# Moving the expert sub-key transposes from the down-projection loop to the start of the final norm

A Trainium2 kernel in raw Bass, reviewed for correctness before it was run.

## The reference

~~~python
import jax, jax.numpy as jnp
from jax import lax
import numpy as np
import math
D_MODEL = 1024
BATCH = 1
SEQ = 256
DEPTH = 1
ATT_HEADS = 8
ATT_KV_HEADS = 2
ATT_HEAD_DIM = 64
ATT_GROUP = ATT_HEADS // ATT_KV_HEADS
WINDOW = 128
ATT_BLOCK = 128
RET_HEADS = 4
RET_KEY_DIM = 128
RET_VAL_DIM = 256
RET_CHUNK = 128
D_FF = -(-8 * D_MODEL // (3 * 256)) * 256
EPS = 1e-6
ATT_Q_W = ATT_HEADS * ATT_HEAD_DIM
ATT_KV_W = ATT_KV_HEADS * ATT_HEAD_DIM
RET_QK_W = RET_HEADS * RET_KEY_DIM
RET_V_W = RET_HEADS * RET_VAL_DIM
IN_WIDTHS = (ATT_Q_W, ATT_KV_W, ATT_KV_W, RET_QK_W, RET_QK_W, RET_V_W, RET_V_W, D_MODEL, D_MODEL)
D_IN = sum(IN_WIDTHS)
def rms_norm(x, g):
    xf = x.astype(jnp.float32)
    y = xf * lax.rsqrt(jnp.mean(xf * xf, axis=-1, keepdims=True) + EPS) * g.astype(jnp.float32)
    return y.astype(x.dtype)
def alibi_slopes(n_heads):
    return jnp.exp2(-8.0 * (jnp.arange(n_heads, dtype=jnp.float32) + 1.0) / n_heads)
def sliding_window_attention(q, k, v, sinks):
    b, s, _, hd = q.shape
    nb = s // ATT_BLOCK
    f32 = jnp.float32
    qb = q.astype(f32).reshape(b, nb, ATT_BLOCK, ATT_KV_HEADS, ATT_GROUP, hd) * (hd ** -0.5)
    def band(t):
        tp = jnp.pad(t.astype(f32), ((0, 0), (ATT_BLOCK, 0), (0, 0), (0, 0)))
        prev = tp[:, :s].reshape(b, nb, ATT_BLOCK, ATT_KV_HEADS, hd)
        cur = tp[:, ATT_BLOCK:].reshape(b, nb, ATT_BLOCK, ATT_KV_HEADS, hd)
        return jnp.concatenate([prev, cur], axis=2)
    kb, vb = band(k), band(v)
    i = jnp.arange(ATT_BLOCK)[:, None]
    j = jnp.arange(2 * ATT_BLOCK)[None, :]
    dist = i + ATT_BLOCK - j
    key_pos = jnp.arange(nb)[:, None, None] * ATT_BLOCK - ATT_BLOCK + j[None]
    valid = (dist >= 0) & (dist < WINDOW) & (key_pos >= 0)
    slopes = alibi_slopes(ATT_HEADS).reshape(ATT_KV_HEADS, ATT_GROUP)
    scores = jnp.einsum('bnikgd,bnjkd->bnkgij', qb, kb) - slopes[:, :, None, None] * dist.astype(f32)
    scores = jnp.where(valid[None, :, None, None], scores, -jnp.inf)
    sink = jnp.broadcast_to(sinks.astype(f32).reshape(ATT_KV_HEADS, ATT_GROUP)[None, None, :, :, None, None],
                            scores.shape[:-1] + (1,))
    probs = jax.nn.softmax(jnp.concatenate([scores, sink], axis=-1), axis=-1)[..., :-1]
    out = jnp.einsum('bnkgij,bnjkd->bnikgd', probs, vb)
    return out.reshape(b, s, ATT_Q_W)
def retention_chunkwise(q, k, v):
    b, s, h, dk = q.shape
    dv = v.shape[-1]
    nc = s // RET_CHUNK
    f32 = jnp.float32
    log_g = jnp.log(1.0 - jnp.exp2(-5.0 - jnp.arange(h, dtype=f32)))
    idx = jnp.arange(RET_CHUNK, dtype=f32)
    diff = idx[:, None] - idx[None, :]
    decay_intra = jnp.where(diff >= 0, jnp.exp(log_g[:, None, None] * jnp.maximum(diff, 0.0)), 0.0)
    decay_q = jnp.exp(log_g[:, None] * (idx + 1.0)).T[None, :, :, None]
    decay_k = jnp.exp(log_g[:, None] * (RET_CHUNK - 1.0 - idx)).T[None, :, :, None]
    decay_chunk = jnp.exp(log_g * RET_CHUNK)[None, :, None, None]
    def to_chunks(t):
        return t.astype(f32).reshape(b, nc, RET_CHUNK, h, t.shape[-1]).transpose(1, 0, 2, 3, 4)
    qc, kc, vc = to_chunks(q), to_chunks(k * (dk ** -0.5)), to_chunks(v)
    def step(state, inp):
        qi, ki, vi = inp
        scores = jnp.einsum('bihd,bjhd->bhij', qi, ki) * decay_intra
        o = jnp.einsum('bhij,bjhv->bihv', scores, vi)
        o = o + jnp.einsum('bihd,bhdv->bihv', qi, state) * decay_q
        state = decay_chunk * state + jnp.einsum('bjhd,bjhv->bhdv', ki * decay_k, vi)
        return state, o
    state0 = jnp.zeros((b, h, dk, dv), f32)
    _, o = lax.scan(step, state0, (qc, kc, vc))
    return o.transpose(1, 0, 2, 3, 4).reshape(b, s, h, dv)
def head_group_norm(o, gain):
    b, s, h, dv = o.shape
    mu = jnp.mean(o, axis=-1, keepdims=True)
    var = jnp.mean(jnp.square(o - mu), axis=-1, keepdims=True)
    return ((o - mu) * lax.rsqrt(var + EPS)).reshape(b, s, h * dv) * gain.astype(jnp.float32)
def first_inputs(seed: int = 0) -> dict:
    key = jax.random.key(seed)
    ks = jax.random.split(key, 16)
    f32 = jnp.float32
    def w(k, shape, fan_in):
        return jax.random.normal(k, shape, f32) * (fan_in ** -0.5)
    return {
        "x": jax.random.normal(ks[0], (BATCH, SEQ, D_MODEL), f32),
        "norm_mix": 1.0 + 0.02 * jax.random.normal(ks[1], (DEPTH, D_MODEL), f32),
        "w_in": w(ks[2], (DEPTH, D_MODEL, D_IN), D_MODEL),
        "att_sinks": 0.5 * jax.random.normal(ks[3], (DEPTH, ATT_HEADS), f32),
        "ret_gn_gain": 1.0 + 0.02 * jax.random.normal(ks[4], (DEPTH, RET_V_W), f32),
        "w_att_o": w(ks[5], (DEPTH, ATT_Q_W, D_MODEL), ATT_Q_W),
        "w_ret_o": w(ks[6], (DEPTH, RET_V_W, D_MODEL), RET_V_W),
        "w_out": w(ks[7], (DEPTH, D_MODEL, D_MODEL), D_MODEL),
        "norm_ffn": 1.0 + 0.02 * jax.random.normal(ks[8], (DEPTH, D_MODEL), f32),
        "w_gate": w(ks[9], (DEPTH, D_MODEL, D_FF), D_MODEL),
        "w_up": w(ks[10], (DEPTH, D_MODEL, D_FF), D_MODEL),
        "w_down": w(ks[11], (DEPTH, D_FF, D_MODEL), D_FF),
        "final_norm": 1.0 + 0.02 * jax.random.normal(ks[12], (D_MODEL,), f32),
    }
def first_block(x, norm_mix, w_in, att_sinks, ret_gn_gain, w_att_o, w_ret_o, w_out,
              norm_ffn, w_gate, w_up, w_down, final_norm):
    b, s, _ = x.shape
    offsets = [int(o) for o in np.cumsum(IN_WIDTHS)[:-1]]
    for l in range(DEPTH):
        h = rms_norm(x, norm_mix[l])
        proj = h @ w_in[l]
        aq, ak, av, rq, rk, rv, rg, ga, gr = jnp.split(proj, offsets, axis=-1)
        att = sliding_window_attention(
            aq.reshape(b, s, ATT_HEADS, ATT_HEAD_DIM),
            ak.reshape(b, s, ATT_KV_HEADS, ATT_HEAD_DIM),
            av.reshape(b, s, ATT_KV_HEADS, ATT_HEAD_DIM),
            att_sinks[l]).astype(x.dtype)
        ret = retention_chunkwise(
            rq.reshape(b, s, RET_HEADS, RET_KEY_DIM),
            rk.reshape(b, s, RET_HEADS, RET_KEY_DIM),
            rv.reshape(b, s, RET_HEADS, RET_VAL_DIM))
        ret = head_group_norm(ret, ret_gn_gain[l]).astype(x.dtype) * jax.nn.silu(rg)
        merged = jax.nn.sigmoid(ga) * (att @ w_att_o[l]) + jax.nn.sigmoid(gr) * (ret @ w_ret_o[l])
        x = x + merged @ w_out[l]
        h = rms_norm(x, norm_ffn[l])
        x = x + (jax.nn.silu(h @ w_gate[l]) * (h @ w_up[l])) @ w_down[l]
    return rms_norm(x, final_norm)
CHUNK = 64
MIX_A_WIDTH = D_MODEL // 2
MIX_B_WIDTH = D_MODEL - MIX_A_WIDTH
A_GROUPS = 8
A_GROUP_DIM = MIX_A_WIDTH // A_GROUPS
A_BLOCK = 128
B_HEADS = 8
B_HEAD_DIM = MIX_B_WIDTH // B_HEADS
B_LEFT_CHUNKS = 8
B_BAND = (B_LEFT_CHUNKS + 1) * CHUNK
REL_CLIP = 128
PEER_HEADS = 8
PEER_NKEYS = 128
PEER_EXPERTS = PEER_NKEYS * PEER_NKEYS
PEER_QDIM = 256
PEER_HALF = PEER_QDIM // 2
PEER_TOPK = 16
PEER_TOKEN_BLOCK = 128
IN_COLS = 2 * MIX_A_WIDTH + 3 * MIX_B_WIDTH
NEG_INF = -1e30
def rms_norm_2(x, g):
    xf = x.astype(jnp.float32)
    y = xf * lax.rsqrt(jnp.mean(xf * xf, axis=-1, keepdims=True) + EPS)
    return (y * g.astype(jnp.float32)).astype(x.dtype)
def gmlp_spatial_gating(u, v, norm_g, w_s, b_s):
    bsz, s, _ = u.shape
    u = jax.nn.gelu(u)
    v = rms_norm_2(jax.nn.gelu(v), norm_g)
    nblk = s // A_BLOCK
    v = v.reshape(bsz, nblk, A_BLOCK, A_GROUPS, A_GROUP_DIM)
    pos = jnp.arange(A_BLOCK)
    mask = (pos[None, :] // CHUNK) <= (pos[:, None] // CHUNK)
    w = jnp.where(mask[None], w_s, jnp.zeros_like(w_s)).astype(v.dtype)
    sp = jnp.einsum('gij,bnjgc->bnigc', w, v) + b_s.T.astype(v.dtype)[None, None, :, :, None]
    return u * sp.reshape(bsz, s, MIX_A_WIDTH)
def banded_chunk_attention(q, k, v, q_g, k_g, rel_bias):
    bsz, s, _ = q.shape
    nc = s // CHUNK
    pad = B_LEFT_CHUNKS * CHUNK
    q = rms_norm_2(q.reshape(bsz, nc, CHUNK, B_HEADS, B_HEAD_DIM), q_g)
    k = rms_norm_2(k.reshape(bsz, s, B_HEADS, B_HEAD_DIM), k_g)
    v = v.reshape(bsz, s, B_HEADS, B_HEAD_DIM)
    padw = ((0, 0), (pad, 0), (0, 0), (0, 0))
    kp = jnp.pad(k, padw).reshape(bsz, nc + B_LEFT_CHUNKS, CHUNK, B_HEADS, B_HEAD_DIM)
    vp = jnp.pad(v, padw).reshape(bsz, nc + B_LEFT_CHUNKS, CHUNK, B_HEADS, B_HEAD_DIM)
    band_idx = jnp.arange(nc)[:, None] + jnp.arange(B_LEFT_CHUNKS + 1)[None, :]
    kb = kp[:, band_idx].reshape(bsz, nc, B_BAND, B_HEADS, B_HEAD_DIM)
    vb = vp[:, band_idx].reshape(bsz, nc, B_BAND, B_HEADS, B_HEAD_DIM)
    scores = jnp.einsum('bcihd,bcjhd->bhcij', q, kb).astype(jnp.float32) * (B_HEAD_DIM ** -0.5)
    qi = jnp.arange(CHUNK)[:, None] + pad
    kj = jnp.arange(B_BAND)[None, :]
    rel_idx = jnp.clip(qi - kj, -REL_CLIP, REL_CLIP) + REL_CLIP
    bias = rel_bias.astype(jnp.float32)[:, rel_idx]
    valid = kj >= (pad - jnp.arange(nc)[:, None] * CHUNK)
    scores = scores + bias[None, :, None]
    scores = jnp.where(valid[None, None, :, None, :], scores, NEG_INF)
    p = jax.nn.softmax(scores, axis=-1).astype(v.dtype)
    out = jnp.einsum('bhcij,bcjhd->bcihd', p, vb)
    return out.reshape(bsz, s, MIX_B_WIDTH)
def peer_ffn(x, w_query, sub_keys, expert_u, expert_v):
    bsz, s, d = x.shape
    tokens = x.reshape(-1, PEER_TOKEN_BLOCK, d)
    def block(xb):
        q = (xb @ w_query).reshape(PEER_TOKEN_BLOCK, PEER_HEADS, 2, PEER_HALF)
        sc = jnp.einsum('thpd,hpkd->thpk', q, sub_keys).astype(jnp.float32)
        s_top, i_top = lax.top_k(sc, PEER_TOPK)
        cand = s_top[:, :, 0, :, None] + s_top[:, :, 1, None, :]
        cand_idx = i_top[:, :, 0, :, None] * PEER_NKEYS + i_top[:, :, 1, None, :]
        cand = cand.reshape(PEER_TOKEN_BLOCK, PEER_HEADS, PEER_TOPK * PEER_TOPK)
        cand_idx = cand_idx.reshape(PEER_TOKEN_BLOCK, PEER_HEADS, PEER_TOPK * PEER_TOPK)
        best, pos = lax.top_k(cand, PEER_TOPK)
        eidx = jnp.take_along_axis(cand_idx, pos, axis=-1)
        g = jax.nn.softmax(best, axis=-1)
        u = jnp.take(expert_u, eidx, axis=0)
        h = jax.nn.gelu(jnp.einsum('thkd,td->thk', u, xb))
        vv = jnp.take(expert_v, eidx, axis=0)
        return jnp.einsum('thk,thkd->td', (g * h.astype(jnp.float32)).astype(xb.dtype), vv)
    return lax.map(block, tokens).reshape(bsz, s, d)
def second_inputs(seed: int = 0) -> dict:
    key = jax.random.key(seed)
    ks = jax.random.split(key, 16)
    f32 = jnp.float32
    nrm = lambda k, shape, sc: jax.random.normal(k, shape, f32) * sc
    return {
        "x": nrm(ks[0], (BATCH, SEQ, D_MODEL), 1.0),
        "ln_mix_g": 1.0 + nrm(ks[1], (DEPTH, D_MODEL), 0.02),
        "w_in": nrm(ks[2], (DEPTH, D_MODEL, IN_COLS), D_MODEL ** -0.5),
        "gmlp_norm_g": 1.0 + nrm(ks[3], (DEPTH, MIX_A_WIDTH), 0.02),
        "gmlp_w_s": nrm(ks[4], (DEPTH, A_GROUPS, A_BLOCK, A_BLOCK), A_BLOCK ** -0.5),
        "gmlp_b_s": 1.0 + nrm(ks[5], (DEPTH, A_GROUPS, A_BLOCK), 0.1),
        "q_norm_g": 1.0 + nrm(ks[6], (DEPTH, B_HEAD_DIM), 0.02),
        "k_norm_g": 1.0 + nrm(ks[7], (DEPTH, B_HEAD_DIM), 0.02),
        "rel_bias": nrm(ks[8], (DEPTH, B_HEADS, 2 * REL_CLIP + 1), 0.1),
        "w_out": nrm(ks[9], (DEPTH, D_MODEL, D_MODEL), D_MODEL ** -0.5),
        "ln_ffn_g": 1.0 + nrm(ks[10], (DEPTH, D_MODEL), 0.02),
        "peer_w_query": nrm(ks[11], (DEPTH, D_MODEL, PEER_HEADS * PEER_QDIM), D_MODEL ** -0.5),
        "peer_sub_keys": nrm(ks[12], (DEPTH, PEER_HEADS, 2, PEER_NKEYS, PEER_HALF), PEER_HALF ** -0.5),
        "peer_u": nrm(ks[13], (DEPTH, PEER_EXPERTS, D_MODEL), D_MODEL ** -0.5),
        "peer_v": nrm(ks[14], (DEPTH, PEER_EXPERTS, D_MODEL), 0.1),
    }
def second_block(x, ln_mix_g, w_in, gmlp_norm_g, gmlp_w_s, gmlp_b_s, q_norm_g, k_norm_g, rel_bias,
              w_out, ln_ffn_g, peer_w_query, peer_sub_keys, peer_u, peer_v):
    a0, a1 = MIX_A_WIDTH, 2 * MIX_A_WIDTH
    q0, k0, v0 = a1, a1 + MIX_B_WIDTH, a1 + 2 * MIX_B_WIDTH
    for l in range(DEPTH):
        xn = rms_norm_2(x, ln_mix_g[l])
        proj = xn @ w_in[l]
        a_out = gmlp_spatial_gating(proj[..., :a0], proj[..., a0:a1],
                                    gmlp_norm_g[l], gmlp_w_s[l], gmlp_b_s[l])
        b_out = banded_chunk_attention(proj[..., q0:k0], proj[..., k0:v0], proj[..., v0:],
                                       q_norm_g[l], k_norm_g[l], rel_bias[l])
        x = x + jnp.concatenate([a_out, b_out], axis=-1) @ w_out[l]
        x = x + peer_ffn(rms_norm_2(x, ln_ffn_g[l]), peer_w_query[l], peer_sub_keys[l],
                         peer_u[l], peer_v[l])
    return x
def setup_inputs(seed=0):
    out = dict(first_inputs(seed))
    for name, value in second_inputs(seed + 1).items():
        if name != "x":
            out[name + "_2"] = value
    return out
def reference(
    x, norm_mix, w_in, att_sinks, ret_gn_gain, w_att_o, w_ret_o, w_out, norm_ffn, w_gate, w_up,
    w_down, final_norm, ln_mix_g_2, w_in_2, gmlp_norm_g_2, gmlp_w_s_2, gmlp_b_s_2, q_norm_g_2,
    k_norm_g_2, rel_bias_2, w_out_2, ln_ffn_g_2, peer_w_query_2, peer_sub_keys_2, peer_u_2,
    peer_v_2,
):
    x = first_block(
        x, norm_mix, w_in, att_sinks, ret_gn_gain, w_att_o, w_ret_o, w_out, norm_ffn, w_gate,
        w_up, w_down, final_norm,
    )
    return second_block(
        x, ln_mix_g_2, w_in_2, gmlp_norm_g_2, gmlp_w_s_2, gmlp_b_s_2, q_norm_g_2, k_norm_g_2,
        rel_bias_2, w_out_2, ln_ffn_g_2, peer_w_query_2, peer_sub_keys_2, peer_u_2, peer_v_2,
    )
_drawn_inputs = setup_inputs
def setup_inputs(seed=0):
    import zlib
    import numpy as np
    out = dict(_drawn_inputs(seed))
    spreads = {}
    factors = {'norm_mix': 3.041,
     'att_sinks': 9.862,
     'ret_gn_gain': 6.869,
     'norm_ffn': 3.694,
     'ln_mix_g_2': 3.991,
     'gmlp_norm_g_2': 20.04,
     'q_norm_g_2': 8.0,
     'k_norm_g_2': 8.0,
     'rel_bias_2': 22.477,
     'ln_ffn_g_2': 64.0,
     'gmlp_b_s_2': 3.485}
    for name, (base, spread) in spreads.items():
        noise = np.random.default_rng([zlib.crc32(name.encode()), seed]).standard_normal(out[name].shape)
        drawn = base * np.exp(spread * noise) if base else spread * noise
        out[name] = __import__('jax').numpy.asarray(drawn.astype(out[name].dtype))
    for name, factor in factors.items():
        out[name] = (out[name] * factor).astype(out[name].dtype)
    return out
~~~

## The kernel before

This version passed the check below.

Parts that the change does not touch are left out, as marked.

~~~python
import math
from contextlib import ExitStack
import concourse.bass as bass
from concourse import mybir
def two_block_kernel(
    nc, x, norm_mix, w_in, att_sinks, ret_gn_gain, w_att_o, w_ret_o, w_out, norm_ffn, w_gate, w_up, w_down,
    final_norm, ln_mix_g_2, w_in_2, gmlp_norm_g_2, gmlp_w_s_2, gmlp_b_s_2, q_norm_g_2, k_norm_g_2, rel_bias_2,
    w_out_2, ln_ffn_g_2, peer_w_query_2, peer_sub_keys_2, peer_u_2, peer_v_2, out,
):
    f32, f32r, u32 = mybir.dt.float32, mybir.dt.float32r, mybir.dt.uint32
    ALU, ACT, AX = mybir.AluOpType, mybir.ActivationFunctionType, mybir.AxisListType
    ds = bass.ds
    P = 128
    S, D = x.shape[1], x.shape[2]
    TB = S // P
    KD = D // P
    EPS = 1e-6
    MASKED = -1e30
    HEADS, KV_HEADS, HD = 8, 2, 64
    GROUP = HEADS // KV_HEADS
    RH, RK, RV = 4, 128, 256
    FF = w_gate.shape[2]
    IN2 = w_in_2.shape[2]
    HALF = D // 2
    NKEYS, TOPK, PEER_HEADS = 128, 16, 8
    HP = 2 * PEER_HEADS
    REL = rel_bias_2.shape[2]
    CHUNK = 512
    AQ, AK, AV, RQ, RKO, RVO = 0, 512, 640, 768, 1280, 1792
    RG, GA, GR = 2816, 3840, 4864
# ... lines 31 to 33 left out
    RET_SCALE = RK ** -0.5
    HD_SCALE = HD ** -0.5
    C_IN, C_ATT, C_RET, C_OUT, C_FF, C_DOWN, C_IN2, C_OUT2, C_QUERY, C_END = 0, 12, 14, 16, 18, 29, 40, 45, 47, 51
    N_FF = FF // 256
# ... lines 38 to 44 left out
    TR = numbered(("norm1", 4), ("gains", 1), ("ws", 2), ("q_att", 4), ("k_att", 1), ("ret_qk", 4), ("p_att", 6),
                  ("att", 2), ("ret", 4), ("merged", 4), ("norm2", 4), ("ff", 11), ("keys", 4), ("norm3", 4),
                  ("qk_band", 8), ("p_band", 6), ("mixed", 4), ("norm4", 4), ("query", 8))
    SPLIT = numbered(("norm1", 4), ("att", 2), ("ret", 4), ("merged", 4), ("norm2", 4), ("ff", 11), ("norm3", 4), ("mixed", 4), ("norm4", 4))
    MM = numbered(("s_att", 6), ("ret_s", 4), ("o_att", 2), ("ret_state", 2), ("ret_o", 4),
                  ("s_band", 6), ("gate", 2), ("o_band", 2), ("peer_s", 8))
    RS = numbered(("norm1", 2), ("ret", 1), ("norm2", 2), ("final", 4), ("band", 1), ("gate", 1), ("norm4", 2))
    NORM = numbered(("norm1", 1), ("norm2", 1), ("norm3", 1), ("norm4", 1))
    SCORE_JOBS = [(0, 0, 4), (0, 4, 4), (1, 0, 2), (1, 2, 2), (1, 4, 2), (1, 6, 2)]
    G_RET, G_BS, G_Q, G_K, G_ROWS = 0, 8, 16, 17, 18
    PE_LAST = 11
    RING = 8
    ctx = ExitStack()
    with ctx:
        def sb(name, shape, dt=f32):
            return ctx.enter_context(nc.sbuf_tensor(name, shape, dt))
        def sem(name):
            return ctx.enter_context(nc.semaphore(name))
        RAW, BIG, ARENA = 4 * 2048, TB * IN1, 11776
        AT_RAW = 0
        AT_BIG = AT_RAW + RAW
        AT_ARENA = AT_BIG + BIG
        SLAB = AT_ARENA + ARENA
        slab_at = nc.sbuf_base + (-nc.sbuf_base) % 32
        ctx.enter_context(nc.sbuf_tensor("slab", [P, SLAB], f32))
# ... lines 70 to 79 left out
        proj2 = at("proj2", AT_BIG, [P, TB, IN2])
        raw_keys = at("raw_keys", AT_BIG, [P, HP, P])
        ffn_row = at("ffn_row", AT_BIG + 2048, [P, D])
        mix2_row = at("mix2_row", AT_BIG + 3072, [P, D])
# ... lines 84 to 87 left out
        peer_row = at("peer_row", AT_BIG + 8704, [P, D])
        keys_t = at("keys_t", AT_BIG + 9728, [P, HP, P])
        raw_ws = at("raw_ws", AT_ARENA, [P, 8, P])
        probs_of = [at("probs0", AT_ARENA, [P, HEADS, P])[:], at("probs1", AT_ARENA + 1024, [P, HEADS, 2 * P])[:]]
# ... lines 92 to 121 left out
        rel_dram = nc.dram_tensor("rel_ext_dram", [HEADS, 512], f32)
# ... lines 123 to 133 left out
        T = AT_ARENA + 8192
# ... lines 135 to 158 left out
        gemm = [ctx.enter_context(nc.psum_tensor(f"gemm{i}", [P, CHUNK], f32)) for i in range(4)]
        trb = [ctx.enter_context(nc.psum_tensor(f"trb{i}", [P, CHUNK], f32)) for i in range(2)]
        mmb = [ctx.enter_context(nc.psum_tensor(f"mmb{i}", [P, CHUNK], f32)) for i in range(2)]
        x_landed, ident_made = [sem("x_landed0"), sem("x_landed1")], sem("ident_made")
        gains_landed, aux_landed, sinks_landed = sem("gains_landed"), sem("aux_landed"), sem("sinks_landed")
        mix_landed, ffn_landed, late_landed = sem("mix_landed"), sem("ffn_landed"), sem("late_landed")
        w_landed = [[sem(f"w_landed{p}{h}") for h in range(2)] for p in range(2)]
        hi_ready, lo_ready = sem("hi_ready"), sem("lo_ready")
# ... lines 167 to 275 left out
        def _(pool):
# ... lines 277 to 305 left out
            pool.dma_start(ffn_row[:], norm_ffn[0].partition_broadcast(P)).then_inc(ffn_landed, 16)
            pool.dma_start(raw_keys[:], peer_sub_keys_2[0].rearrange("h a k d -> k (h a) d")).then_inc(late_landed, 16)
            pool.dma_start(rel_toep[:], bass.AP(tensor=rel_dram, offset=P, ap=[[1, P], [512, HEADS], [1, 256]])).then_inc(late_landed, 16)
            for dst, src in ((final_row, final_norm), (mix2_row, ln_mix_g_2[0]), (gate_row, gmlp_norm_g_2[0]), (peer_row, ln_ffn_g_2[0])):
                pool.dma_start(dst[:], src.partition_broadcast(P)).then_inc(late_landed, 16)
            c = C_QUERY + 1
            for q in range(1, 4):
# ... lines 313 to 333 left out
        def _(act):
# ... lines 335 to 365 left out
            def softmax_exp(first, b):
                act.wait_ge(max_ready, first + b + 1)
                for h in range(HEADS):
                    nc.scalar.activation(probs_of[b][:, h, :], probs_of[b][:, h, :], ACT.Exp, bias=neg_mx[:, b, h:h + 1],
                                         accum_out=den[:, b, h:h + 1]).then_inc(exp_done, 1)
            def tr_out_copy(n, dst, rows=P, scale=1.0, tiles=4):
                act.wait_ge(tr_filled, n + 1)
                nc.scalar.activation(dst, trb[n % 2][0:rows, :].rearrange("p (k t) -> p k t", k=tiles), ACT.Copy, scale=scale).then_inc(tr_out[n % 2], 1)
            def mm_out_copy(n, dst):
                act.wait_ge(mm_filled, n + 1)
                nc.scalar.activation(dst, mmb[n % 2][:], ACT.Copy).then_inc(mm_out[n % 2], 1)
            def hi_columns(name, jobs=range(4), dst=hT[0], gain=None):
                for n in jobs:
                    half, b = job_of(name, n)
                    t = TR[name] + n
# ... lines 381 to 417 left out
            hi_at(2)
            chunk_out(1, 1, lambda b: proj[:, b, AK:AK + 256], width=256)
            hi_at(3)
            chunk_out(2, 0, lambda b: proj[:, b, RQ:RQ + CHUNK])
            hi_at(4, quarters=(0,))
            softmax_exp(0, 0)
            hi_at(4, quarters=(1, 2, 3))
            chunk_out(3, 1, lambda b: proj[:, b, RKO:RKO + CHUNK])
            softmax_exp(0, 1)
            act.wait_ge(sink_ready, 1)
            nc.scalar.activation(sink_e[:], sink_e[:], ACT.Exp).then_inc(exp_done, 1)
            for c in (4, 5):
                hi_at(c + 1)
                chunk_out(c, c % 2, lambda b: proj[:, b, RVO + (c - 4) * CHUNK:RVO + (c - 3) * CHUNK])
            for q in range(3):
                for n in (2 * q, 2 * q + 1):
                    tr_out_copy(TR["p_att"] + n, probs_t[:, 4 * n:4 * n + 4, :])
                hi_at(7, quarters=(q,))
            hi_at(7, quarters=(3,))
            chunk_out(6, 0, lambda b: proj[:, b, RG:RG + CHUNK], ACT.Silu)
            for b in range(TB):
                hi_at(8, quarters=(b,))
                mm_out_copy(MM["o_att"] + b, proj[:, b, AQ:AQ + CHUNK])
            hi_at(8, quarters=(2,))
            for h in range(2):
                mm_out_copy(MM["ret_state"] + h, state[:, 2 * h:2 * h + 2, :].rearrange("p h v -> p (h v)"))
            hi_at(8, quarters=(3,))
            chunk_out(7, 1, lambda b: proj[:, b, RG + CHUNK:RG + 2 * CHUNK], ACT.Silu)
            hi_at(9, quarters=(0, 1, 2))
            for b in range(TB):
                t = TR["att"] + b
                act.wait_ge(tr_filled, t + 1)
                nc.scalar.activation(attT[0][:, :, b * P:(b + 1) * P], trb[t % 2][:].rearrange("p (k t) -> p k t", k=4), ACT.Copy).then_inc(tr_hi, 1)
            hi_at(9, quarters=(3,))
            for c in (8, 9, 10, 11):
                if c > 8:
                    hi_at(c + 1, n=(1024 if c + 1 < C_ATT else 512))
                chunk_out(c, c % 2, lambda b: proj[:, b, GA + (c - 8) * CHUNK:GA + (c - 7) * CHUNK], ACT.Sigmoid)
                if c == 8:
                    root("ret", TB * RH)
            hi_columns("ret", gain=G_RET)
            nc.scalar.preload_act_table(ACT.Sqrt)
            hi_at(13, n=512)
            hi_at(14)
            hi_at(15)
            hi_columns("merged", (0, 1))
            hi_at(16)
            hi_columns("merged", (2, 3))
            hi_at(17)
            for b in range(TB):
                residual_in(C_OUT, b)
                squares(b, 0)
            norm_behind("norm2", C_OUT + 1)
            nc.scalar.preload_act_table(ACT.Silu)
            def ff_gate(c, par):
                for b in range(TB):
                    act.wait_ge(g_filled[b], c + 1)
                    nc.scalar.activation(ff_silu[:, par, b, :], gemm[2 * par + b][:, 0:256], ACT.Silu).then_inc(ff_silu_ready, 1)
            def ff_hi(f, par):
                p = (TR["ff"] + par) % 2
                act.wait_ge(tr_filled, f + (TR["ff"] + 1))
                nc.scalar.activation(ffT[0][:, ds(f * 2, 2), :].rearrange("p k t -> p (k t)"), trb[p][:], ACT.Copy).then_inc(tr_hi, 1)
            hi_at(C_FF + 1)
            ff_gate(C_FF, 0)
            with act.Fori(0, 4) as i:
                for j in range(2):
                    hi(i * 2 + (C_FF + 1 + j), j, i * 32 + landed(C_FF + 2 + j))
                    ff_gate(i * 2 + (C_FF + 1 + j), 1 - j)
                    ff_hi(i * 2 + j, j)
            hi_at(C_FF + 10)
            ff_gate(C_FF + 9, 1)
            ff_hi(8, 0)
            hi_at(C_DOWN, n=512)
            ff_gate(C_FF + 10, 0)
            ff_hi(9, 1)
            hi_at(C_DOWN + 1, n=512)
            ff_hi(10, 0)
            nc.scalar.preload_act_table(ACT.Sqrt)
            for n in range(2, 4):
                hi_at(C_DOWN + n, n=512)
            for n in range(4):
                tr_out_copy(TR["keys"] + n, keys_t[:, 4 * n:4 * n + 4, :])
            with act.Fori(0, 3) as i:
                for j in range(2):
                    hi(i * 2 + (C_DOWN + 3 + j), (C_DOWN + 4 + j) % 2, i * 16 + landed(C_DOWN + 4 + j), n=512)
            hi_at(C_DOWN + 10, n=512)
            def squares_of(b, src, junk, at, ready):
                for half in range(2):
                    ready(half)
                    j = 2 * (2 * b + half)
                    nc.scalar.activation(junk[:, j:j + 2, :].rearrange("p k t -> p (k t)"), src[:, b, half * CHUNK:(half + 1) * CHUNK], ACT.Square,
                                         scale=D ** -0.5, accum_out=ss[:, at + 2 * b + half:at + 2 * b + half + 1]).then_inc(squared, 1)
            def root_at(at, job):
                act.wait_ge(var_ready, job + 1)
                nc.scalar.activation(sd[:, at:at + 1], var[:, at:at + 1], ACT.Sqrt).then_inc(sd_ready, 1)
            for b in range(TB):
                squares_of(b, x_sb, hT[0], 0, lambda half: act.wait_ge(g_free[2 * half + b], (C_IN2 - 2 + half) // 2 + 1))
                if b == 1:
                    hi_columns("norm3", (0,))
                root_at(b, RS["final"] + 2 * b)
                squares_of(b, xn, hT[1], 4, lambda half: act.wait_ge(final_ready, 2 * b + half + 1))
                if b == 1:
                    hi_columns("norm3", (1,))
                hi_at(C_IN2, quarters=(b,))
                root_at(2 + b, RS["final"] + 2 * b + 1)
            hi_at(C_IN2, quarters=(2, 3))
            hi_columns("norm3", (2, 3))
            for n in range(3):
                hi_at(C_IN2 + n + 1)
                chunk_out(C_IN2 + n, n % 2, lambda b: proj2[:, b, IN2_COLS[n]:IN2_COLS[n] + CHUNK])
                if n == 1:
                    root("band", 32)
            for n in range(8):
                b, is_k, four = n // 4, (n // 2) % 2, n % 2
                if is_k:
                    tr_out_copy(TR["qk_band"] + n, kT2[:, 4 * four:4 * four + 4, b * P:(b + 1) * P], rows=HD, scale=gains[0:HD, G_K:G_K + 1])
            hi_at(C_IN2 + 4, quarters=(0,))
            softmax_exp(2, 0)
            hi_at(C_IN2 + 4, quarters=(1,))
            softmax_exp(2, 1)
            hi_at(C_IN2 + 4, quarters=(2, 3))
            chunk_out(C_IN2 + 3, 1, lambda b: proj2[:, b, HALF:D], ACT.Gelu_apprx_tanh)
            for b in range(TB):
                act.wait_ge(g_free[2 + b], (C_IN2 + 3) // 2 + 1)
                nc.scalar.activation(xn[:, b, 0:HALF], proj2[:, b, HALF:D], ACT.Square, accum_out=ss[:, b:b + 1]).then_inc(squared, 1)
            root("gate", TB)
            nc.scalar.preload_act_table(ACT.Gelu_apprx_tanh)
            hi_at(C_OUT2)
            chunk_out(C_IN2 + 4, 0, lambda b: proj2[:, b, 0:HALF], ACT.Gelu_apprx_tanh)
            for n in range(6):
                tr_out_copy(TR["p_band"] + n, probs_t[:, 4 * n:4 * n + 4, :])
            for b in range(TB):
                mm_out_copy(MM["o_band"] + b, proj2[:, b, D:D + HALF])
            hi_columns("mixed")
            nc.scalar.preload_act_table(ACT.Sqrt)
            hi_at(C_OUT2 + 1)
            for b in range(TB):
                residual_in(C_OUT2, b)
                squares(b, 0)
            norm_behind("norm4", C_OUT2 + 1)
            def queries_out(n, b):
                c = C_QUERY + n
                tile_out(c, c % 2, b, qp[:, n % 2, b, :])
            def query_columns(n, b):
                tr_out_copy(TR["query"] + 2 * n + b, qpT[:, n % 2, :, b * P:(b + 1) * P])
            def scores_out(n, b):
                at = b * PEER_HEADS + 2 * n
                mm_out_copy(MM["peer_s"] + 2 * n + b, peer_sc[:, at:at + 2, :].rearrange("p n k -> p (n k)"))
            def best_exp(n, par):
                act.wait_ge(best_ready, n + 1)
                nc.scalar.activation(g_exp[par][:], best[par][:], ACT.Exp, bias=neg_best[par][:], accum_out=g_sum[par][:]).then_inc(gexp_done, 1)
            queries_out(0, 0)
            query_columns(0, 0)
            hi_at(C_QUERY + 1, quarters=(0,))
            scores_out(0, 0)
            hi_at(C_QUERY + 1, quarters=(1, 2, 3))
            queries_out(0, 1)
            query_columns(0, 1)
            scores_out(0, 1)
            for n in range(1, 4):
                if n < 3:
                    hi_at(C_QUERY + n + 1)
                else:
                    best_exp(0, 0)
                    nc.scalar.preload_act_table(ACT.Gelu_apprx_tanh)
                for step in (queries_out, query_columns, scores_out):
                    for b in range(TB):
                        step(n, b)
            def weigh(n, par, rows=TOPK):
                act.wait_ge(u_free, n * TOPK + (RING + TOPK))
                nc.scalar.activation(hid_g[par][:], hid[par][:], ACT.Gelu_apprx_tanh).then_inc(gelu_done, 1)
                act.wait_ge(wgt_ready, n + 1)
                for k in range(rows):
                    act.wait_ge(v_free, n * TOPK + (RING + k - 3))
                    nc.scalar.activation(diag[k % 4][:], ident[:], ACT.Copy, scale=wgt[par][:, k:k + 1]).then_inc(diag_ready, 1)
            weigh(0, 0)
            best_exp(1, 1)
            weigh(1, 1)
            with act.Fori(0, TB * PEER_HEADS // 2 - 2) as i:
                for par in range(2):
                    best_exp(i * 2 + (2 + par), par)
                    weigh(i * 2 + (2 + par), par)
            best_exp(14, 0)
            weigh(14, 0)
# ... lines 602 to 604 left out
        def _(dve):
            me = Steps(dve, dve_step)
            V = nc.vector
# ... lines 608 to 613 left out
            def lo_at(c, **kw):
                lo(c - 1, c % 2, **kw)
            def lo_columns(name, jobs=range(4), gain=None):
                for n in jobs:
                    half, b = job_of(name, n)
                    t = TR[name] + n
# ... lines 620 to 644 left out
            SQUARES = numbered(("norm1", 4), ("norm2", 4), ("final", 8), ("gate", 2), ("norm4", 4))
# ... lines 646 to 670 left out
            for n in range(2):
# ... lines 672 to 675 left out
                lo_at(1, n=512, quarters=(2 * n, 2 * n + 1))
            def query_heads(jobs):
                for n in jobs:
                    b, four = n // 2, n % 2
                    t = TR["q_att"] + n
# ... lines 681 to 697 left out
            dve.wait_ge(sinks_landed, 16)
            def alibi_scores(jobs):
                for n in jobs:
                    b, h0, hn = SCORE_JOBS[n]
                    m, w = MM["s_att"] + n, (b + 1) * P
# ... lines 703 to 870 left out
            lo_at(C_DOWN + 10, n=512)
            dve.wait_ge(late_landed, 6 * 16)
            def down_in(b, halves=range(2)):
                dve.wait_ge(g_filled[b], C_IN2)
# ... lines 875 to 1046 left out
            PER = me.n - steps
# ... lines 1048 to 1079 left out
        def _(pe):
# ... lines 1081 to 1090 left out
            def mm_ready(n):
                pe.wait_ge(mm_out[n % 2], n // 2 + 1)
            def turn(n, sources, rows=P):
                bank = tr_bank(n)
                for i, src in enumerate(sources):
# ... lines 1096 to 1123 left out
            def product_at(c, **kw):
                product(c, c % 2, c // 2, **kw)
            def columns(name, source, jobs):
                for n in jobs:
                    half, b = job_of(name, n)
                    rows = source(n, half, b)
                    turn(TR[name] + n, [rows[:, i * P:(i + 1) * P] for i in range(4)])
            def columns_ready(name):
                def wait(q, b):
# ... lines 1133 to 1140 left out
            pe.wait_ge(ident_made, 1)
            def spatial_weights(jobs):
                pe.wait_ge(aux_landed, 16)
                for n in jobs:
                    turn(TR["ws"] + n, [raw_ws[:, 4 * n + i, :] for i in range(4)])
            def gain_columns():
                pe.wait_ge(gains_landed, 4 * 16)
                turn(TR["gains"], [gain_rows[:]])
                spatial_weights((0,))
            product_at(0, by_tile=True, ready=columns_ready("norm1"),
                       before={(0, 0): norm_columns("norm1", 0), (3, 0): norm_columns("norm1", 1), (1, 1): gain_columns, (3, 1): lambda: spatial_weights((1,))})
            def turn_query_heads(jobs):
                for b in range(TB):
                    pe.wait_ge(g_free[b], 1)
                for n in jobs:
                    b, four = n // 2, n % 2
                    turn(TR["q_att"] + n, [proj[:, b, AQ + (4 * four + i) * HD:AQ + (4 * four + i + 1) * HD] for i in range(4)], rows=HD)
            def turn_key_heads():
                for b in range(TB):
                    pe.wait_ge(g_free[2 + b], 1)
                turn(TR["k_att"], [proj[:, b, AK + g * HD:AK + (g + 1) * HD] for g in range(KV_HEADS) for b in range(TB)], rows=HD)
            def scores(name, keys, jobs=range(6)):
                for n in jobs:
                    b, h0, hn = SCORE_JOBS[n]
                    bank, w = mm_bank(MM[name] + n), (b + 1) * P
                    for h in range(hn):
                        last = nc.tensor.matmul(bank[:, h * w:(h + 1) * w], qT[:, h0 + h, b * P:(b + 1) * P], keys(h0 + h)[:, 0:w],
                                                start=True, stop=True)
                    last.then_inc(mm_filled, 1)
            def att_scores(jobs):
                if 0 in jobs:
                    for n in range(4):
                        tr_ready(TR["q_att"] + n)
                    tr_ready(TR["k_att"])
                scores("s_att", lambda h: kT[:, h // GROUP, :], jobs)
            def turn_ret(heads):
                for j in range(2):
                    for b in range(TB):
                        pe.wait_ge(g_free[2 * j + b], 2)
                for h in heads:
                    turn(TR["ret_qk"] + h, [proj[:, b, at + h * RK:at + (h + 1) * RK] for at in (RQ, RKO) for b in range(TB)])
            product_at(1, width=256, before={(2, 0): lambda: turn_query_heads((0, 1))})
            product_at(2, before={(1, 0): lambda: turn_query_heads((2, 3)), (2, 0): turn_key_heads})
            product_at(3, before={(q, 0): (lambda q=q: att_scores((2 * q, 2 * q + 1))) for q in range(3)})
            product_at(4)
            product_at(5, before={(1, 0): lambda: turn_ret((0, 1)), (2, 0): lambda: turn_ret((2, 3))})
            def turn_probs(p_name, first, jobs=range(6)):
                for n in jobs:
                    b, h0, hn = SCORE_JOBS[n]
                    if n in (0, 2):
                        pe.wait_ge(probs_ready, first + b + 1)
                    turn(TR[p_name] + n, [probs_of[b][:, h0 + h, kb * P:(kb + 1) * P] for h in range(hn) for kb in range(b + 1)])
            def mix_values(p_name, o_name, values, tiles=range(TB)):
                for b in tiles:
# ... lines 1195 to 1213 left out
                pe.wait_ge(ret_kd_ready, RH)
                for j in range(2):
                    pe.wait_ge(g_free[2 * j], 3)
                for n in range(2):
                    bank = mm_bank(MM["ret_state"] + n)
                    for i in range(2):
                        h = 2 * n + i
                        last = nc.tensor.matmul(bank[:, i * RV:(i + 1) * RV], proj[:, 0, RKO + h * RK:RKO + (h + 1) * RK],
                                                proj[:, 0, RVO + h * RV:RVO + (h + 1) * RV], start=True, stop=True)
                    last.then_inc(mm_filled, 1)
            def ret_out(heads):
                for n in range(2):
                    mm_ready(MM["ret_state"] + n)
                for j in range(2):
                    pe.wait_ge(g_free[2 * j + 1], 3)
                for h in heads:
                    pe.wait_ge(ret_qd_ready, h + 1)
                    mm_ready(MM["ret_s"] + h)
                    bank = mm_bank(MM["ret_o"] + h)
                    for c in range(TB):
                        last = nc.tensor.matmul(bank[:, c * RV:(c + 1) * RV], ret_s[:, h, c, :], proj[:, c, RVO + h * RV:RVO + (h + 1) * RV],
                                                start=True, stop=(c == 0))
                    last = nc.tensor.matmul(bank[:, RV:2 * RV], ret_qk[:, h, 0, P:2 * P], state[:, h, :], start=False, stop=True)
                    last.then_inc(mm_filled, 1)
            def turn_att():
                for b in range(TB):
                    mm_ready(MM["o_att"] + b)
                    turn(TR["att"] + b, [proj[:, b, i * P:(i + 1) * P] for i in range(4)])
            product_at(6, before={**{(q, 0): (lambda q=q: turn_probs("p_att", 0, (2 * q, 2 * q + 1))) for q in range(3)}, (3, 0): lambda: ret_scores((0, 1))})
            product_at(7, before={(0, 0): lambda: ret_scores((2, 3)), (1, 0): lambda: att_values(0), (2, 0): lambda: att_values(1), (3, 0): ret_state})
            product_at(8, before={(1, 0): lambda: ret_out((0, 1)), (2, 0): lambda: ret_out((2, 3)), (3, 0): turn_att})
            for c in range(9, C_ATT):
                product_at(c)
            def ret_rows(n, half, b):
                pe.wait_ge(ret_ready, n + 1)
                return proj[:, b, RVO + half * CHUNK:RVO + (half + 1) * CHUNK]
            def merged_rows(n, half, b):
                pe.wait_ge(merged_ready, n + 1)
                return proj[:, b, GA + half * CHUNK:GA + (half + 1) * CHUNK]
            for b in range(TB):
                tr_ready(TR["att"] + b)
            product_at(C_ATT, lhs=attT, k_tiles=4, before={(0, 0): lambda: columns("ret", ret_rows, (0, 1)), (2, 0): lambda: columns("ret", ret_rows, (2, 3))})
            product_at(C_ATT + 1, lhs=attT, k_tiles=4)
            product_at(C_RET, ready=columns_ready("ret"))
            product_at(C_RET + 1, before={(2, 0): lambda: columns("merged", merged_rows, (0, 1))})
            product_at(C_OUT, before={(1, 0): lambda: columns("merged", merged_rows, (2, 3))}, ready=columns_ready("merged"))
            product_at(C_OUT + 1, by_tile=True, before={(3, 1): norm_columns("norm2", 0)})
            n_ff = TR["ff"]
            def ff_rows_turned(i, par):
                p = (n_ff + par) % 2
                for b in range(TB):
                    pe.wait_ge(g_free[2 * par + b], i + (C_FF // 2 + 1))
                pe.wait_ge(tr_out[p], i + (n_ff + par) // 2)
                for fk in range(2):
                    for b in range(TB):
                        at = fk * S + b * P
                        last = nc.tensor.transpose(trb[p][:, at:at + P], ff_rows[:, par, b, fk * P:(fk + 1) * P], ident[:])
                last.then_inc(tr_filled, 1)
            product_at(C_FF, by_tile=True, ready=columns_ready("norm2"), before={(3, 0): norm_columns("norm2", 1)})
            with pe.Fori(0, 5) as i:
                product(i * 2 + (C_FF + 1), 1, i + (C_FF + 1) // 2)
                ff_rows_turned(i, 0)
                product(i * 2 + (C_FF + 2), 0, i + (C_FF + 2) // 2)
                ff_rows_turned(i, 1)
            for f in range(N_FF):
                c = C_DOWN + f
                last_f = f == N_FF - 1
                for q, b in [(q, b) for b in range(TB) for q in range(4)] if last_f else [(q, b) for q in range(4) for b in range(TB)]:
                    k, n = q // 2, q % 2
                    if b == 0:
                        pe.wait_ge(lo_ready, 4 * c + q + 1)
                    if q == 0:
                        tr_ready(n_ff + f)
                    if f == 0 and k == 0:
                        pe.wait_ge(g_free[2 * n + b], C_DOWN // 2 + (1 - n))
                    last = three(gemm[2 * n + b][:], [a[:, 2 * f + k, :] for a in ffT], [w[:, q, 0:CHUNK] for w in w_split], b,
                                 f == 0 and k == 0, last_f and k == 1)
                    done(q, b, last)
                if f == 0:
                    ff_rows_turned(5, 0)
                if f == 3:
                    pe.wait_ge(late_landed, 6 * 16)
                    for n in range(4):
                        turn(TR["keys"] + n, [raw_keys[:, 4 * n + i, :] for i in range(4)])
            product_at(C_IN2, by_tile=True, ready=columns_ready("norm3"), before={(0, 0): norm_columns("norm3", 0), (3, 0): norm_columns("norm3", 1)})
            product_at(C_IN2 + 1)
            product_at(C_IN2 + 2)
            for n in range(8):
                b, is_k, four = n // 4, (n // 2) % 2, n % 2
                if n % 4 == 0:
                    pe.wait_ge(qk_normed, b + 1)
                at = D + HALF * is_k + 4 * four * HD
                turn(TR["qk_band"] + n, [proj2[:, b, at + i * HD:at + (i + 1) * HD] for i in range(4)], rows=HD)
            for n in range(6, 8):
                tr_ready(TR["qk_band"] + n)
            scores("s_band", lambda h: kT2[:, h, :])
            product_at(C_IN2 + 3)
            product_at(C_IN2 + 4)
            pe.wait_ge(gate_v_ready, TB)
            for b in range(TB):
                bank = mm_bank(MM["gate"] + b)
                for g in range(8):
                    last = nc.tensor.matmul(bank[:, g * HD:(g + 1) * HD], ws_t[:, g, :], proj2[:, b, HALF + g * HD:HALF + (g + 1) * HD],
                                            start=True, stop=True)
                last.then_inc(mm_filled, 1)
            turn_probs("p_band", 2)
            for b in range(TB):
                pe.wait_ge(g_free[b], (C_IN2 + 2) // 2 + 1)
            mix_values("p_band", "o_band", lambda kb, h: proj2[:, kb, 2 * D + h * HD:2 * D + (h + 1) * HD])
            def mixed_rows(n, half, b):
                if half == 0:
                    pe.wait_ge(mixed_a_ready, b + 1)
                else:
                    mm_ready(MM["o_band"] + b)
                return proj2[:, b, D * half:D * half + HALF]
            product_at(C_OUT2, before={(0, 0): lambda: columns("mixed", mixed_rows, (0, 1)), (1, 0): lambda: columns("mixed", mixed_rows, (2, 3))},
                       ready=columns_ready("mixed"))
            product_at(C_OUT2 + 1, by_tile=True, before={(3, 1): norm_columns("norm4", 0)})
            def turn_queries(n, tiles=range(TB)):
                c = C_QUERY + n
                for b in tiles:
                    pe.wait_ge(g_free[2 * (c % 2) + b], c // 2 + 1)
                    turn(TR["query"] + 2 * n + b, [qp[:, n % 2, b, i * P:(i + 1) * P] for i in range(4)])
            def key_scores(n, tiles=range(TB)):
                for b in tiles:
                    tr_ready(TR["query"] + 2 * n + b)
                    bank = mm_bank(MM["peer_s"] + 2 * n + b)
                    for i in range(4):
                        last = nc.tensor.matmul(bank[:, i * P:(i + 1) * P], qpT[:, n % 2, i, b * P:(b + 1) * P], keys_t[:, 4 * n + i, :],
                                                start=True, stop=True)
                    last.then_inc(mm_filled, 1)
            product_at(C_QUERY, by_tile=True, ready=columns_ready("norm4"),
                       before={(3, 0): norm_columns("norm4", 1), (1, 1): lambda: turn_queries(0, (0,)), (2, 1): lambda: key_scores(0, (0,))})
            for n in range(3):
                tiles = (1,) if n == 0 else range(TB)
                product_at(C_QUERY + n + 1, before={(1, 0): lambda: turn_queries(n, tiles), (2, 0): lambda: key_scores(n, tiles)})
            turn_queries(3)
            key_scores(3)
            for c in range(2):
                for b in range(TB):
                    pe.wait_ge(g_free[2 * c + b], (C_END - 1 - (1 - c if (C_END - 1) % 2 else c)) // 2 + 1)
            def add_rows(b, i, rows=TOPK, end=False):
                for k in range(rows):
                    pe.wait_ge(diag_ready, i * TOPK + (b * PEER_HEADS * TOPK + k + 1))
                    pe.wait_ge(v_landed[k % RING], i * 32 + (b * PEER_HEADS * 32 + 16 * (k // RING + 1)))
                    for n in range(2):
                        last = nc.tensor.matmul(gemm[2 * b + n][:], diag[k % 4][:], v_ring[:, k % RING, n * CHUNK:(n + 1) * CHUNK],
                                                start=False, stop=(end and k == rows - 1))
                    last.then_inc(v_free, 1)
            for b in range(TB):
                for n in range(2):
                    nc.tensor.matmul(gemm[2 * b + n][:], ident[:], x_sb[:, b, n * CHUNK:(n + 1) * CHUNK], start=True, stop=False)
                with pe.Fori(0, PEER_HEADS - 1) as i:
                    add_rows(b, i)
                add_rows(b, PEER_HEADS - 1, TOPK if b < TB - 1 else PE_LAST, end=True)
NAMES = ["x", "norm_mix", "w_in", "att_sinks", "ret_gn_gain", "w_att_o", "w_ret_o", "w_out", "norm_ffn", "w_gate", "w_up", "w_down",
         "final_norm", "ln_mix_g_2", "w_in_2", "gmlp_norm_g_2", "gmlp_w_s_2", "gmlp_b_s_2", "q_norm_g_2", "k_norm_g_2", "rel_bias_2",
         "w_out_2", "ln_ffn_g_2", "peer_w_query_2", "peer_sub_keys_2", "peer_u_2", "peer_v_2"]
def kernel(**inputs):
    import numpy as np
    import concourse.bacc as bacc
    from concourse.bass_utils import run_bass_kernel_spmd
    nc = bacc.Bacc("TRN2", target_bir_lowering=False, num_devices=1)
    arrays, args = {}, []
    for name in NAMES:
        a = np.ascontiguousarray(inputs[name])
        arrays[f"in_{name}"] = a
        args.append(nc.dram_tensor(f"in_{name}", a.shape, mybir.dt.from_np(a.dtype), kind="ExternalInput").ap())
    out = nc.dram_tensor("out", inputs["x"].shape, mybir.dt.float32, kind="ExternalOutput").ap()
# ... lines 1383 to 1386 left out
~~~

## The change

The four jobs of PE transposes of `raw_keys`, and the ScalarE copies that move them into `keys_t`, leave the middle of the down projection, where they interrupt a dense stream of matmuls and weight splits. PE now turns the keys right after the last down-projection matmul, while it would otherwise wait for the final norm and norm3. ScalarE copies two banks out during tile 0 and two during tile 1, so both transpose banks are free before the norm3 columns need them.

~~~diff
--- before.py
+++ after.py
@@ -494,10 +494,8 @@
             ff_hi(10, 0)
             nc.scalar.preload_act_table(ACT.Sqrt)
             for n in range(2, 4):
                 hi_at(C_DOWN + n, n=512)
-            for n in range(4):
-                tr_out_copy(TR["keys"] + n, keys_t[:, 4 * n:4 * n + 4, :])
             with act.Fori(0, 3) as i:
                 for j in range(2):
                     hi(i * 2 + (C_DOWN + 3 + j), (C_DOWN + 4 + j) % 2, i * 16 + landed(C_DOWN + 4 + j), n=512)
             hi_at(C_DOWN + 10, n=512)
@@ -506,19 +504,25 @@
                     ready(half)
                     j = 2 * (2 * b + half)
                     nc.scalar.activation(junk[:, j:j + 2, :].rearrange("p k t -> p (k t)"), src[:, b, half * CHUNK:(half + 1) * CHUNK], ACT.Square,
                                          scale=D ** -0.5, accum_out=ss[:, at + 2 * b + half:at + 2 * b + half + 1]).then_inc(squared, 1)
+            def key_columns(jobs):
+                for n in jobs:
+                    tr_out_copy(TR["keys"] + n, keys_t[:, 4 * n:4 * n + 4, :])
             def root_at(at, job):
                 act.wait_ge(var_ready, job + 1)
                 nc.scalar.activation(sd[:, at:at + 1], var[:, at:at + 1], ACT.Sqrt).then_inc(sd_ready, 1)
             for b in range(TB):
                 squares_of(b, x_sb, hT[0], 0, lambda half: act.wait_ge(g_free[2 * half + b], (C_IN2 - 2 + half) // 2 + 1))
                 if b == 1:
+                    key_columns((2, 3))
                     hi_columns("norm3", (0,))
                 root_at(b, RS["final"] + 2 * b)
                 squares_of(b, xn, hT[1], 4, lambda half: act.wait_ge(final_ready, 2 * b + half + 1))
                 if b == 1:
                     hi_columns("norm3", (1,))
+                if b == 0:
+                    key_columns((0, 1))
                 hi_at(C_IN2, quarters=(b,))
                 root_at(2 + b, RS["final"] + 2 * b + 1)
             hi_at(C_IN2, quarters=(2, 3))
             hi_columns("norm3", (2, 3))
@@ -1290,12 +1294,11 @@
                                  f == 0 and k == 0, last_f and k == 1)
                     done(q, b, last)
                 if f == 0:
                     ff_rows_turned(5, 0)
-                if f == 3:
-                    pe.wait_ge(late_landed, 6 * 16)
-                    for n in range(4):
-                        turn(TR["keys"] + n, [raw_keys[:, 4 * n + i, :] for i in range(4)])
+            pe.wait_ge(late_landed, 6 * 16)
+            for n in range(4):
+                turn(TR["keys"] + n, [raw_keys[:, 4 * n + i, :] for i in range(4)])
             product_at(C_IN2, by_tile=True, ready=columns_ready("norm3"), before={(0, 0): norm_columns("norm3", 0), (3, 0): norm_columns("norm3", 1)})
             product_at(C_IN2 + 1)
             product_at(C_IN2 + 2)
             for n in range(8):
~~~

## The check

The check is the build for the chip, then a run in the instruction-level simulator with its race detector on. The run must end, and the outputs must be finite and agree with the reference within bounds. The ways it can end:

A. it passes
B. a data race: two accesses to the same memory (SBUF, PSUM or DRAM) that nothing orders, a PSUM bank conflict among them
C. a semaphore race: a wait that different increments can meet, or an increment or clear that is not ordered with a wait and can change what the wait sees
D. deadlock or hang: instructions wait on each other for ever, whether the build finds the cycle, the simulator stops, or the run times out
E. NaN or inf turns up in an output or on the way
F. wrong values: finite, but they differ from the reference by more than the check allows
G. a read of memory that was never written or still holds another tile's data, or an access out of bounds
H. the build refuses the kernel: no space, an operand or instruction that the hardware rules do not allow, or a check of the builder such as low-precision accumulation
I. the chip stops the program with an error

## The review, before the run

**Transpose job order.** Summing the `TR` table gives `ff` 36–46, `keys` 47–50 and `norm3` 51–54. PE still issues 46 at `f == 0`, then 47–50, then 51 onwards inside `product_at(C_IN2, ...)`. ScalarE's order is `ff_hi(10, 0)` (46), keys 47 and 48 at `b == 0`, keys 49 and 50 at `b == 1`, then `hi_columns("norm3", (0,))` (51). The two orders agree, so each `tr_filled >= n + 1` still names its own job.

**Deadlock, the place to distrust most.** There are only two `trb` banks, and the four key jobs are drained in two visits.
- Jobs 47 and 48 need jobs 45 and 46 drained. The loop's `tr_ready(n_ff + f)` already waited for these at f = 9 and 10.
- After the last down matmul, PE waits only for `late_landed`. Its six transfers give exactly 6 * 16, and DVE already waits for the same count.
- Job 49 needs `tr_out[1]` = 24 and job 50 needs `tr_out[0]` = 25. ScalarE gives both in `key_columns((0, 1))`, before anything in tile 1.
- Job 51 needs `tr_out[1]` = 25 and job 52 needs `tr_out[0]` = 26. Both come from `key_columns((2, 3))`, which stands before `hi_columns("norm3", (0,))`. Swapping those two lines would hang; this order does not.

At `b == 0`, before the key copies, ScalarE waits for `final_ready`, which needs DVE's `down_in`. That needs the finished down products, which PE issues before the keys, and the six transfers of `late_landed`, for which DVE already waits. DVE then waits for the second root of tile 0. It is delayed by two copies whose inputs PE can always produce. PE's wait for tile 0 of norm3 needs that root, which precedes tile 1. No cycle closes.

**Semaphore races.** `tr_out` is incremented by DVE for split jobs and by ScalarE for keys. The next increment of either semaphore needs the next job in that bank to be filled. PE fills it only after seeing the previous count, so no other increment can meet a wait.

**`raw_keys` lives longer.** It covers `AT_BIG` to +2048, under `proj2` tile 0. The later visible writer is ScalarE's `chunk_out(C_IN2 + n, ...)`. It runs after ScalarE itself waited for `tr_filled` to reach 51, and after `g_filled` for a product behind the transposes. `ffn_row` and `mix2_row` start at +2048 and +3072, so they are clear. `xn` cannot lie there, because it later serves as a junk output while `proj2` is live. The remaining doubt is a hidden DVE scratch write to that range during f = 4..10 or the final norm; no shown line suggests one.

**`keys_t`.** It spans +9728 to +11776, exactly the end of `BIG`. It is written later than before, so earlier users are further away. `key_scores` has no wait of its own on the copies, but PE passes the bank waits of 51 and 52 first, which cover all four.

**PSUM.** The Trainium skill's PSUM page says that different engines must not touch one bank and quadrant together. The keys use `trb`, while DVE drains the down sums from `gemm`. Within `trb`, ScalarE reads one bank while PE fills the other, and refilling waits for `tr_out`.

**Junk buffers and `hT`.** The `squares_of` outputs and the norm3 columns keep their relative order. The inserted copies write neither `hT` nor `ss`.

**Activation tables and numerics.** The copies use `ACT.Copy` between Square and Sqrt. The skill's ScalarE page lists copy among the functions present in every set. Values, scale and layout are unchanged: `4 * n + i` on PE and `4 * n:4 * n + 4` on ScalarE.

**Python.** `key_columns` is defined before the loop and `tr_out_copy` is in scope. The down loop is unrolled, so no trip-dependent count changes. The old calls are removed on both engines, so the totals match.

Chances: A 93, B 2, C 1, D 2, E 0.5, F 0.5, G 0.5, H 0.3, I 0.2.
Forecast: A

## The result

The version passed the check.

## Which parts matter

Each of these was run through the same check:

- the change without its part at lines 498 to 499 (from `for n in range(4):`) of the kernel before: deadlocked ("DeadlockException: Deadlock detected! / simulate(): machine quiescent with 10 timeline(s) still parked — deadlock: /   core 0 I-1346: parked on SemWait { wait: SyncWait { sync_type: semaphore, id: 123, ant_name: Some("tr_filled"), wait_mode: sem_ge_imm, wait_value: Some(48), wait_reg: None }, receive_overhead_ns: 8 }")
- the change without its part at lines 1294 to 1297 (from `if f == 3:`) of the kernel before: deadlocked ("DeadlockException: Deadlock detected! / simulate(): machine quiescent with 23 timeline(s) still parked — deadlock: /   core 0 I-1386: parked on SemWait { wait: SyncWait { sync_type: semaphore, id: 115, ant_name: Some("w_used"), wait_mode: sem_ge_reg, wait_value: None, wait_reg: Some("Activation_tmp_1383") }, receive_overhead_ns: 8 }")

## Why

The riskiest place was a deadlock across two things PE and ScalarE share: the two `trb` banks and the stream of split weights. Two runs with one part left out show that each engine's key work must stand where the other expects it.

**ScalarE's old copies kept.** The waiter is ScalarE at `tr_out_copy(TR["keys"] + n, ...)`. In its stream this stands after the splits up to `C_DOWN + 3` and before `with act.Fori(0, 3)`, which makes the high halves from `C_DOWN + 4` on. The holder is PE, which now turns the keys only after the whole down loop. At f = 4 PE needs `pe.wait_ge(lo_ready, 4 * c + q + 1)`. That chunk's splits depend on the ScalarE loop standing behind the wait. The link from high to low half is in lines left out, so it is inferred. The run deadlocked with `tr_filled` parked at `wait_value: Some(48)`, exactly key job 47 plus one. The complete change has no key copy there.

**PE's old turns kept at `f == 3`.** Jobs 47 and 48 fit into the two banks. Job 49 needs `tr_out[1]` at 24, so it needs job 47 copied out. That copy now stands after ScalarE's loop and after `hi_at(C_DOWN + 10, n=512)`. ScalarE, earlier in its own stream, waits in a split for `w_used`. PE's later down products would have to release it, and PE stands before them. The run deadlocked with a `w_used` wait on a register named `Activation_tmp_1383`. The lines that wait on or increment `w_used` are not shown, so its place in the split and PE's part in that count are inferred.

**The new place.** PE's down loop ends before `pe.wait_ge(late_landed, 6 * 16)`, so ScalarE's down-projection splits and the down sums that feed the final norm no longer depend on a key turn. `key_columns((0, 1))` frees the banks for jobs 49 and 50. `key_columns((2, 3))` brings `tr_out[1]` to 25 and `tr_out[0]` to 26, which norm3 jobs 51 and 52 need. It stands before `hi_columns("norm3", (0,))`. With those two lines swapped, ScalarE would wait for job 51 while PE waited for job 49's copy. That would hang (not run).

**Buffers.** `raw_keys` is read later than before. The visible writer of the same range is `chunk_out(C_IN2 + n, ...)`, for `proj2` tile 0. ScalarE reaches it only after copying all four key jobs, so it has waited for all the transposes. `keys_t` is complete before `key_scores`, because PE has already passed the bank waits for 51 and 52. The copies keep the same indices and scale, so the values are unchanged.

The whole change passed with the race detector on. The runs do not separate the two new ScalarE places from each other: neither the split into two pairs nor the position within each tile was tried alone. DVE's code around the final norm is largely left out, so the absence of a DVE write into `raw_keys` rests on the pass. Whether the move saves time is not shown.

## On a chip

The check compares results and ordering and shows no timing, so whether PE really gains from turning the keys in the gap before the final norm stays open for a chip; nothing shown settles it. The order of PE and ScalarE on the `trb` banks rests on `tr_filled` and `tr_out` in the code, and the Trainium skill's PSUM page says that two engines' accesses overlapping in time in one bank and quadrant raise a collision error on the chip and can give wrong data.

## The review in hindsight

The forecast was right. The deciding step was to number the transpose jobs and give each bank wait its count: 49 against `tr_out[1]` = 24, 50 against 25, 51 and 52 against 25 and 26. The run with ScalarE's old copies kept confirms where the key jobs start, since it parked on 48, the count that key job 47 waits for; no run printed the drain counts.

One weakness is real. The review closed the removal with "The old calls are removed on both engines, so the totals match." That is true, but totals are the weaker reason. Both runs hung because of position, with the key work of one engine standing ahead of the weight splits or down products the other needed. The review checked the new place thoroughly but did not state that the two removals depend on each other. Its claim that swapping two lines would hang was not run.

## What to carry to other kernels

When work shared by two in-order engines moves, check whether the producer and the consumer must move together, and what each engine still has behind its wait. Equal numbers of fills and copies are not enough: both partial versions here deadlocked because of where the key work stood in the weight stream, before any total mattered. With two banks and four jobs, write down the drain count each job needs and find the line that supplies it ahead of any later wait on the other engine.
